# A change to a kernel

A Trainium2 kernel in raw Bass. Each change is traced through the code before it is run; then its result is given, and at the end why.

## The inputs

From the reference program:

~~~python
D_MODEL = 2048
BATCH = 1
SEQ = 256
DEPTH = 2
DEC_BATCH = 1
DEC_SEQ = 32
PAST_LEN = 256
CHUNK = 64
N_MIXERS = 2
N_LRU_LAYERS = (DEPTH + 1) // 2
N_POOL_LAYERS = DEPTH // 2
D_RNN = D_MODEL
LRU_HEADS = 8
LRU_BLOCK = D_RNN // LRU_HEADS
CONV_WIDTH = 4
LRU_C = 8.0
POOL_WINDOWS = (2, 4, 8, 16)
POOL_GROUPS = 4
POOL_GROUP_DIM = D_MODEL // POOL_GROUPS
POOL_STATE = max(POOL_WINDOWS) - 1
MOE_GROUPS = 4
MOE_EXPERTS_PER_GROUP = 4
N_EXPERTS = MOE_GROUPS * MOE_EXPERTS_PER_GROUP
MOE_TOP_K = 2
D_EXPERT = 512
DEEPNORM_ALPHA = (2.0 * DEPTH) ** 0.25
DEEPNORM_BETA = (8.0 * DEPTH) ** -0.25
LN_EPS = 1e-5
kernel_name = "hawk_pool_hmoe_stream_step"
F32 = jnp.float32
~~~

The reference program's inputs, by name, type and shape:

~~~text
x_prompt: float32 [1, 256, 2048]
x_sample: float32 [1, 32, 2048]
state_lru_h: float32 [1, 1, 2048]
state_lru_conv: float32 [1, 1, 3, 2048]
state_pool: float32 [1, 1, 15, 2048]
lru_w_in: float32 [1, 2048, 4096]
lru_conv_w: float32 [1, 4, 2048]
lru_conv_b: float32 [1, 2048]
lru_w_a: float32 [1, 8, 256, 256]
lru_b_a: float32 [1, 8, 256]
lru_w_x: float32 [1, 8, 256, 256]
lru_b_x: float32 [1, 8, 256]
lru_lambda: float32 [1, 2048]
lru_w_out: float32 [1, 2048, 2048]
pool_w: float32 [1, 4, 512, 512]
pool_scale: float32 [1, 2048]
ln_g: float32 [2, 2, 2048]
ln_b: float32 [2, 2, 2048]
moe_router_g_w: float32 [2, 2048, 4]
moe_router_g_b: float32 [2, 4]
moe_router_e_w: float32 [2, 2048, 16]
moe_router_e_b: float32 [2, 16]
moe_w_gate_up: float32 [2, 16, 2048, 1024]
moe_w_down: float32 [2, 16, 512, 2048]
~~~

## The kernel

This version passes the check below. Parts that the changes do not touch are left out, as marked.

~~~python
import numpy as np
import concourse.bass as bass
# ... lines 3 to 8 stand in the diff
AX = mybir.AxisListType
D = 2048
KD = D // 128
TP, TS = 256, 32
T = TP + TS
TILES = [(0, 128), (128, 128), (256, 32)]
HEADS = 8
CW = 4
TG = TP + TS + CW - 1
SEAM = TP + CW - 2
UX = TG + CW - 1
NG, NE = 4, 4
FE = 512
KF = FE // 128
# ... lines 23 to 28 stand in the diff
SLOT0 = 4
C_OUT = 3 * HEADS
# ... lines 31 to 41 stand in the diff
def dmas_of(n):
    return 2 if n < C_OUT and n % 3 == 2 else 1
def ready_at(n):
# ... lines 45 to 50 stand in the diff
    def start(self, i, per):
        self.i, self.per, self.n = i, per, 0
    def __call__(self, ins):
        self.n += 1
        ins.then_inc(self.sem, 1)
# ... lines 56 to 58 left out
def encoder_step(nc, A, O):
    ctx = ExitStack()
    with ctx:
        def sb(name, shape, dt=F32):
            return ctx.enter_context(nc.sbuf_tensor(name, shape, dt))
        def sem(name):
# ... lines 65 to 73 stand in the diff
        ident = sb("ident", [128, 128])
        ones = sb("ones", [128, 128])
        onesd = sb("onesd", [128, 128])
        before = sb("before", [128, 128])
        iota_i = sb("iota_i", [128, 128], I32)
# ... lines 79 to 85 stand in the diff
        half_bx = sb("half_bx", [128, KD])
# ... lines 87 to 100 left out
        gate4 = sb("gate4", [128, 3, 4])
# ... lines 102 to 110 left out
        slotno = sb("slotno", [128, 3, 1])
        route_f = sb("route_f", [128, 8])
        route_i = sb("route_i", [1, 2, 8], I32)
        ps = ctx.enter_context(nc.psum_tensor("ps", [128, 8, 512], F32))
        def carve(tensor, at, *shape):
            n = int(np.prod(shape))
            v = tensor[:, at:at + n]
# ... lines 118 to 148 stand in the diff
        lam_exp = sem("lam_exp")
        vself = sem("vself")
        tr_full = [sem(f"tr_full{i}") for i in range(4)]
# ... lines 152 to 164 left out
        var_ready = [sem(f"var_ready{i}") for i in range(4)]
# ... lines 166 to 172 stand in the diff
        ex_out = [sem(f"ex_out{i}") for i in two]
# ... lines 174 to 187 stand in the diff
        cst_done, cstT_full, cstT_ready = sem("cst_done"), sem("cstT_full"), sem("cstT_ready")
        pst_full, pst_copied = sem("pst_full"), sem("pst_copied")
        pext_ready, pool_diff = sem("pext_ready"), sem("pool_diff")
        out_st, out_y = sem("out_st"), sem("out_y")
# ... lines 192 to 198 left out
        def ring_at(n):
            return ring[:, slot_of(n), :]
        block = ctx.enter_context(nc.Block())
        @block.sync
        def _(eng):
# ... lines 204 to 207 left out
            def lru_head(h, hh, it):
                for j in range(3):
# ... lines 210 to 219 left out
                    else:
                        if it is not None:
                            need = eng.snap(it * 6 + (n - NSLOT + 1))
                            eng.wait_ge(chunks_done, need)
                        for a, w in enumerate((w_a, w_x)):
                            src = w[bass.ds(h * (256 * 256), 256 * 256)]\
                                .rearrange("(k p j) -> p k j", k=2, p=128)
                            eng.dma_start(dst[:, a * 512:(a + 1) * 512].rearrange("p (k j) -> p k j", k=2), src)\
                               .then_inc(ring_ready[slot_of(n)], 16)
# ... lines 229 to 234 left out
            for i in range(N_OUT):
                n = C_OUT + i
                eng.wait_ge(chunks_done, n - NSLOT + 1)
                eng.dma_start(ring_at(n).rearrange("p (k c) -> p k c", c=256), w_out[:, :, i * 256:(i + 1) * 256])\
# ... lines 239 to 250 stand in the diff
                        n += 1
            extra = 0
            for l, base in enumerate((C_MOE0, C_MOE1)):
# ... lines 254 to 261 stand in the diff
                    window_loads(l, eng.snap(w + 0), eng.snap(w + extra), base)
                eng.wait_ge(route_ready[l], 1)
                n_win = eng.value_load(route_i[0:1, l, 0:1], min_val=NG, max_val=NG + MORE)
                with eng.If(n_win > NG):
                    with eng.Fori(NG, n_win) as w:
# ... lines 267 to 270 left out
                if l == 0:
                    extra = eng.snap(n_win - NG)
# ... lines 273 to 279 left out
        def _(eng):
            eng.memset(ident[:, :], 0.0).then_inc(consts, 1)
            eng.memset(before[:, :], 1.0).then_inc(consts, 1)
            eng.memset(ones[:, :], 1.0).then_inc(consts, 1)
            eng.memset(onesd[:, :], 1.0 / D).then_inc(consts, 1)
            eng.wait_ge(consts, 4)
            eng.affine_select(out=ident[:, :], in_=ident[:, :], compare_op=ALU.not_equal, fill=1.0, base=0,
                              pattern=[[-1, 128]], channel_multiplier=1).then_inc(consts, 1)
# ... lines 288 to 299 stand in the diff
            rows(V_CW, A["lru_conv_w"].rearrange("l w (b p) -> (l w b) p", p=128))
            rows(V_CB, A["lru_conv_b"].rearrange("l (b p) -> (l b) p", p=128))
# ... lines 302 to 304 left out
            rows(V_LNG, A["ln_g"].rearrange("l j (b p) -> (l j b) p", p=128))
            rows(V_LNB, A["ln_b"].rearrange("l j (b p) -> (l j b) p", p=128))
# ... lines 307 to 320 stand in the diff
                        continue
                    i, q = n // 4, n % 4
                    t0, m = TILES[i]
                    eng.wait_ge(tr_full[which], n + 1)
# ... lines 325 to 327 left out
                    else:
# ... lines 329 to 344 stand in the diff
            eng.activation(mark[0:1, 31:32], tiny[0:1, 0:1], ACT.Copy).then_inc(ri_read, 1)
            with eng.Fori(0, HEADS // 2) as it:
                for hh in range(2):
                    h = it * 2 + hh
                    eng.wait_ge(chunks_done, it * 6 + (3 * hh + 1))
# ... lines 350 to 354 left out
                    eng.wait_ge(chunks_done, it * 6 + (3 * hh + 2))
                    eng.wait_ge(head_done, it * 2 + (hh + 1))
                    eng.activation(GS[:, :, 0:T], ps[:, 2:4, 0:T], ACT.Square).then_inc(gsq_ready, 1)
# ... lines 358 to 395 left out
            def moe(l):
# ... lines 397 to 402 left out
                if l == 0:
                    eng.wait_ge(cstT_full, 1)
                    eng.activation(cstT[:, :], ps[:, 2, 0:128], ACT.Copy).then_inc(cstT_ready, 1)
# ... lines 406 to 408 left out
                    for j, o in enumerate(dst):
                        eng.dma_start(o.rearrange("(b p) -> b p", p=128), cstT[j:128:8, :]).then_inc(out_st, 16)
# ... lines 411 to 432 stand in the diff
                if l == 0:
                    act_extra.append(eng.snap(n_win - NG))
            act_extra = []
# ... lines 436 to 449 stand in the diff
            layer_norm(3, 3)
            evacuate_x(3, False, range(12))
            eng.wait_ge(out_st, 160)
        @block.tensor
# ... lines 454 to 464 stand in the diff
                    t0, m = TILES[i]
                    if to_feature and q == 0:
                        eng.wait_ge(x_in[i], 16)
                    if n >= 4 and which in (0, 3):
                        eng.wait_ge((tr_act if n % 2 == 0 else tr_dve)[which], (n - 4) // 2 + 1)
                    elif n >= 4:
                        eng.wait_ge(tr_act[which], n - 3)
                    for b in range(4):
                        k = 4 * q + b
                        if to_feature:
                            last = nc.tensor.transpose(ps[:, 4 + n % 4, b * 128:b * 128 + m],
                                                       xtok[0:m, i, k * 128:(k + 1) * 128], ident[0:m, 0:m])
                        else:
# ... lines 478 to 495 stand in the diff
            with eng.Fori(0, HEADS // 2) as it:
                for hh in range(2):
                    for j in range(2):
                        n = 3 * hh + j
                        eng.wait_ge(ring_ready[slot_of(n)], it * (16 * dmas_of(n)) + ready_at(n))
                        if j == 1:
                            eng.wait_ge(gelu_done, it * 2 + (hh + 1))
                        wv = ring_at(n).rearrange("p (k c) -> p k c", c=256)
                        for b in range(2):
                            if j == 0:
                                eng.wait_ge(u_copied, it * 4 + (2 * hh + b + 1))
                            for k in range(KD):
                                last = mm(ps[:, 2 * j + b, 0:T], wv[:, k, b * 128:(b + 1) * 128], xT[:, k, :],
# ... lines 509 to 522 left out
            for i in range(N_OUT):
# ... lines 524 to 527 left out
                wv = ring_at(n).rearrange("p (k c) -> p k c", c=256)
                for b in range(2):
                    for k in range(KD):
                        last = mm(ps[:, (2 * i + b) % 6, 0:T], wv[:, k, b * 128:(b + 1) * 128], yT[:, k, :],
                                  start=(k == 0), stop=(k == KD - 1))
                last.then_inc(chunks_done, 1)
            def layer_norm(n):
                for k in range(KD):
                    eng.wait_ge(sq_ready[n], k + 1)
                    mm(ps[:, 6, 0:T], onesd[:, :], sq[:, k % 2, :], start=(k == 0), stop=(k == KD - 1))\
                        .then_inc(sq_used[n], 1)
# ... lines 539 to 544 stand in the diff
                    for k in range(KD):
                        if i == 0:
                            eng.wait_ge(x_ready[2 * l], k + 1)
                        last = mm(o, xT[:, k, t0:t0 + m], wrT[:, l, :, k], start=False, stop=(k == KD - 1))
                last.then_inc(lg_done[l], 1)
# ... lines 550 to 555 left out
                for j in range(3):
                    last = mm(ps[:, 1, 16:20], ones[:, :], Gh[:, j, :], start=(j == 0), stop=(j == 2))
                last.then_inc(cnt_done[l], 1)
                transpose_x(1 + l, False, range(4, 12))
                if l == 0:
                    eng.wait_ge(cst_done, 1)
# ... lines 562 to 632 stand in the diff
                    pe_extra.append(eng.snap(n_win - NG))
            pe_extra = []
            layer_norm(0)
# ... lines 636 to 649 stand in the diff
                eng.wait_ge(pool_diff, g + 1)
                eng.wait_ge(ring_ready[slot_of(n)], pe_extra[0] * 64 + ready_at(n))
                wv = ring_at(n)[:, 0:2048].rearrange("p (k j) -> p k j", k=4)
                if g >= 1:
                    eng.wait_ge(z_ready[2], 4 * g)
                for b in range(4):
                    for k in range(4):
# ... lines 657 to 663 stand in the diff
            eng.wait_ge(x_ready[3], KD)
            transpose_x(3, False)
        @block.vector
        def _(eng):
            V = nc.vector
            link = SelfOrder(eng, vself)
            TS_, TT_, STT = V.tensor_scalar, V.tensor_tensor, V.scalar_tensor_tensor
# ... lines 671 to 685 left out
            def signal(s, n=1):
                marks.append(0)
                c = len(marks)
                V.memset(mark[0:1, c:c + 1], 0.0).then_inc(s, n)
# ... lines 690 to 700 left out
            signal(uext_free, 1)
            signal(gelu_done, 1)
# ... lines 703 to 712 stand in the diff
            TS_(half_bx[:, :], prmT[:, V_BX * KD:(V_BX + 1) * KD], 0.5, None, ALU.mult)
# ... lines 714 to 803 left out
            def moe(l):
# ... lines 805 to 868 left out
                for x in range(MORE):
                    link(TS_(t4[:, :], mbase[:, :], float(x), None, ALU.is_le))
                    link(TT_(t4[:, :], t4[:, :], gidx[:, :], ALU.mult))
# ... lines 872 to 914 stand in the diff
                eng.wait_ge(zall[1 + 2 * l], 1)
# ... lines 916 to 924 stand in the diff
                    STT(z[:, k, :], ps[:, b, 0:T], prmT[:, c:c + 1], z[:, k, :], ALU.mult, ALU.add)\
# ... lines 926 to 931 left out
            eng.wait_ge(x_ready[1], KD)
            Ls = PW + TP
            for g in range(NG):
                win = 2 << g
# ... lines 936 to 942 stand in the diff
# ... lines 943 to 966 left out
_INS = ["x_prompt", "x_sample", "state_lru_h", "state_lru_conv", "state_pool", "lru_w_in", "lru_conv_w", "lru_conv_b",
        "lru_w_a", "lru_b_a", "lru_w_x", "lru_b_x", "lru_lambda", "lru_w_out", "pool_w", "pool_scale", "ln_g", "ln_b",
        "moe_router_g_w", "moe_router_g_b", "moe_router_e_w", "moe_router_e_b", "moe_w_gate_up", "moe_w_down"]
_OUTS = [("y_prompt", (1, TP, D)), ("y_sample", (1, TS, D)), ("lru_h_prompt", (1, 1, D)),
# ... lines 971 to 977 left out
    A = {name: nc.dram_tensor(f"in_{name}", arrays[f"in_{name}"].shape, F32, kind="ExternalInput").ap() for name in _INS}
    O = {name: nc.dram_tensor(f"out_{name}", shape, F32, kind="ExternalOutput").ap() for name, shape in _OUTS}
# ... lines 980 to 982 left out
~~~

## The check

Each version is built for the chip and then run in the instruction-level simulator with its race detector on. The run must end, and the outputs must be finite and agree with the reference within bounds. A version can fail by a data race, a semaphore race, a deadlock, NaN or inf, wrong values, a read of memory that it has not written, or a refusal by the build. The simulator fills memory that was never written with NaN and refuses most reads of bytes that still belong to an earlier tile. The race detector takes semaphore waits and drains, with what follows from them, as order. Queue order serves between TensorE's matmuls and transposes, except in the row-tile case below; on another engine it does not order a compute instruction's write after an earlier compute instruction's read, whatever the distance. It also counts as data races, when nothing orders them, two engines on one PSUM bank and 32-partition quadrant, reads included; two matmuls from different row tiles of one tiling mode into one bank and quadrant; and two Pool instructions in which different Q7 cores both read or both write the same 16 partitions, the cores being counted from each operand's start partition. A wait on an engine's compute instruction covers its earlier compute instructions. Most reads of SBUF or PSUM bytes last written under another tensor's name are refused, padding included.

## Change 1, to the kernel above

~~~diff
--- before.py
+++ after.py
@@ -3,6 +3,7 @@
 from concourse import mybir
 from contextlib import ExitStack
 F32 = mybir.dt.float32
+F32R = mybir.dt.float32r
 I32 = mybir.dt.int32
 ALU = mybir.AluOpType
 ACT = mybir.ActivationFunctionType
@@ -23,6 +24,7 @@
 W = 96
 MORE = T // (W + 1)
 PW = 15
+PT = TS + PW
 ALPHA = 4.0 ** 0.25
 EPS = 1e-5
 NSLOT, SLOT = 6, 4096
@@ -31,11 +33,19 @@
 N_OUT = 8
 C_MOE0 = C_OUT + N_OUT
 PER_WIN = 24
+DN_WIN = 8
 C_POOL = C_MOE0 + NG * PER_WIN
 C_MOE1 = C_POOL + NG
-GU_DONE = [4, 8, 14, 20]
-DN_DONE = [10, 16, 22, 24]
+DONE_MOE0 = C_MOE0
+DONE_POOL = DONE_MOE0 + NG * DN_WIN
+DONE_MOE1 = DONE_POOL + NG
+NPART, PART = 4, 512
+PARTS_CHUNK = SLOT // PART
+PARTS_GU = 4 * PARTS_CHUNK
+PARTS_WIN = NE * PARTS_GU
 WINDOW_ORDER = [("gu", 0), ("gu", 1), ("dn", 0), ("gu", 2), ("dn", 1), ("gu", 3), ("dn", 2), ("dn", 3)]
+KINDS = [kind for kind, e in WINDOW_ORDER for _ in range(4 if kind == "gu" else 2)]
+WINDOW_POS = {we: sum(4 if k == "gu" else 2 for k, _ in WINDOW_ORDER[:i]) for i, we in enumerate(WINDOW_ORDER)}
 V_CW, V_CB, V_BA, V_BX, V_LAM, V_LNG, V_LNB, V_SCALE, V_H0, V_CONV0 = 0, 4, 5, 6, 7, 8, 12, 16, 17, 18
 def slot_of(n):
     return (n + SLOT0) % NSLOT
@@ -45,6 +55,7 @@
     return 16 * sum(dmas_of(m) for m in range(n % NSLOT, n + 1, NSLOT))
 LRU_LINKS = 28
 MOE_LINKS = 5
+CREDIT = 16
 class SelfOrder:
     def __init__(self, eng, sem):
         self.eng, self.sem, self.n, self.i, self.per = eng, sem, 0, None, 0
@@ -65,9 +76,9 @@
             return ctx.enter_context(nc.semaphore(name))
         ring = sb("ring", [128, NSLOT, SLOT])
         xT = sb("xT", [128, KD, T])
-        z = sb("z", [128, KD, T])
+        z = xT
         xtok = sb("xtok", [128, 3, D])
-        arena = sb("arena", [128, 7616])
+        arena = sb("arena", [128, 4096])
         prmT = sb("prmT", [128, 24 * KD])
         wrT = sb("wrT", [128, 2, 20, KD])
         brow = sb("brow", [1, 2, 20])
@@ -79,7 +90,7 @@
         iota_f = sb("iota_f", [128, 128])
         valid = sb("valid", [128, 3, 1])
         rcount = sb("rcount", [128, 16])
-        poolpre = sb("poolpre", [128, KD, PW])
+        poolpre = sb("poolpre", [128, PW, KD])
         cst = sb("cst", [128, KD, 8])
         cstT = sb("cstT", [128, 128])
         half_ba = sb("half_ba", [128, KD])
@@ -118,31 +129,35 @@
             names = " ".join("abc"[:len(shape)])
             kw = {"abc"[i]: s for i, s in enumerate(shape[1:], 1)}
             return v.rearrange(f"p ({names}) -> p {names}", **kw) if len(shape) > 1 else v
-        xg = carve(arena, 0, KD, W)
-        osb = carve(arena, 1536, D)
-        act = [carve(arena, 3584 + 384 * i, KF, W) for i in range(2)]
-        th = carve(arena, 4352, KF * W)
-        P = carve(arena, 5120, 3, W)
-        S = carve(arena, 5408, T)
-        gbc = carve(arena, 5696, NE, W)
-        grep = arena[:, 6080:7616].rearrange("p (i e c) -> p i e c", i=3, e=NE)
+        whi = sb("whi", [128, NPART, PART], F32R)
+        wlo = sb("wlo", [128, NPART, PART], F32R)
+        xhi = sb("xhi", [128, KD, W], F32R)
+        xlo = sb("xlo", [128, KD, W], F32R)
+        osb = carve(arena, 0, D)
+        act = [carve(arena, 2048 + 384 * i, KF, W) for i in range(2)]
+        th = carve(arena, 2816, FE)
+        P = carve(arena, 3328, 3, W)
+        S = carve(arena, 3616, T)
+        gslot = carve(arena, 3904, NE)
         prow = carve(sq[:, :, :].rearrange("p a t -> p (a t)"), 0, 3, 128)
-        wrow = [(arena[0:16, l * 2560:l * 2560 + 512].rearrange("k (p g) -> k p g", g=4),
-                 arena[0:16, l * 2560 + 512:(l + 1) * 2560].rearrange("k (p g) -> k p g", g=16)) for l in range(2)]
-        pstrow = arena[0:PW, 5120:5120 + D]
-        prow_out = arena[0:PW, 0:2 * D].rearrange("r (s d) -> r s d", s=2)
-        zf = z[:, :, :].rearrange("p k t -> p (k t)")
-        UC, GG, GS, TR, TX, AA, TL = [carve(zf, i * 2 * TG, 2, TG) for i in range(7)]
+        xTf = xT[:, :, :].rearrange("p k t -> p (k t)")
+        wbase = [arena, xTf]
+        wrow = [(b[0:16, 0:512].rearrange("k (p g) -> k p g", g=4),
+                 b[0:16, 512:2560].rearrange("k (p g) -> k p g", g=16)) for b in wbase]
+        pstrow = arena[0:120, 2560:2816].rearrange("r (a p) -> r a p", a=2)
+        prow_out = arena[0:PT, 0:D]
+        UC, GG, GS, TR, TX, AA, TL = [carve(arena, i * 2 * TG, 2, TG) for i in range(7)]
         xtf = xtok[:, :, :].rearrange("p i d -> p (i d)")
         yT = carve(xtf, 0, KD, T)
         PX = PW + TP + PW + TS
         pext, pa, pb = [carve(xtf, i * 4 * PX, 4, PX) for i in range(3)]
         pdiff = [carve(xtf, 12 * PX + i * 4 * T, 4, T) for i in range(2)]
         x_in = [sem(f"x_in{i}") for i in range(3)]
-        prm_in, wr_in, pst_in = sem("prm_in"), sem("wr_in"), sem("pst_in")
+        prm_in, wr_in, pst_in, brow_in = sem("prm_in"), sem("wr_in"), sem("pst_in"), sem("brow_in")
         consts = sem("consts")
         ring_ready = [sem(f"ring_ready{i}") for i in range(NSLOT)]
         chunks_done = sem("chunks_done")
+        hi_ready, lo_ready, parts_used = sem("hi_ready"), sem("lo_ready"), sem("parts_used")
         init_tr = sem("init_tr")
         init_cp = sem("init_cp")
         derived = sem("derived")
@@ -166,7 +181,7 @@
         std_ready = [sem(f"std_ready{i}") for i in range(4)]
         norm_q = [sem(f"norm_q{i}") for i in range(4)]
         x_ready = [sem(f"x_ready{i}") for i in range(4)]
-        ax_ready = [sem(f"ax_ready{i}") for i in range(3)]
+        ax_ready = [sem(f"ax_ready{i}") for i in range(2)]
         two = range(2)
         lg_done = [sem(f"lg_done{i}") for i in two]
         ex_in = [sem(f"ex_in{i}") for i in two]
@@ -174,14 +189,13 @@
         oh_ready = [sem(f"oh_ready{i}") for i in two]
         cnt_done = [sem(f"cnt_done{i}") for i in two]
         route_ready = [sem(f"route_ready{i}") for i in two]
-        grep_ready = [sem(f"grep_ready{i}") for i in two]
         P_ready = [sem(f"P_ready{i}") for i in two]
         aux_full = [sem(f"aux_full{i}") for i in two]
         aux_act = [sem(f"aux_act{i}") for i in two]
         aux_dve = [sem(f"aux_dve{i}") for i in two]
         th_ready = [sem(f"th_ready{i}") for i in two]
-        gu_free = [sem(f"gu_free{i}") for i in two]
-        act_ready = [sem(f"act_ready{i}") for i in two]
+        gated = [sem(f"gated{i}") for i in two]
+        xhi_ready = [sem(f"xhi_ready{i}") for i in two]
         o_act = [sem(f"o_act{i}") for i in two]
         o_dve = [sem(f"o_dve{i}") for i in two]
         vmoe = [sem(f"vmoe{i}") for i in two]
@@ -239,12 +253,22 @@
                    .then_inc(ring_ready[slot_of(n)], 16)
             def window_loads(l, group, seq, base):
                 n = base
+                done = DONE_MOE0 if l == 0 else DONE_MOE1
                 for kind, e in WINDOW_ORDER:
                     for c in range(4 if kind == "gu" else 2):
                         w, per_expert, k = (gu_w[l], D * 2 * FE, 4) if kind == "gu" else (dn_w[l], FE * D, 2)
                         at = eng.snap(group * (NE * per_expert) + (e * per_expert + c * 128 * SLOT))
-                        need = eng.snap(seq * PER_WIN + (n - NSLOT + 1))
-                        eng.wait_ge(chunks_done, need)
+                        p = n - base
+                        last = (p - NSLOT) % PER_WIN
+                        before_w = 0 if p >= NSLOT else 1
+                        upto = KINDS[:last + 1]
+                        dn_need = eng.snap(seq * DN_WIN + (done + upto.count("dn") - before_w * DN_WIN))
+                        lo_need = eng.snap(seq * PARTS_WIN + (l * NG * PARTS_WIN + CREDIT + PARTS_CHUNK *
+                                           (upto.count("gu") - before_w * KINDS.count("gu"))))
+                        if KINDS[last] == "dn" or before_w:
+                            eng.wait_ge(chunks_done, dn_need)
+                        if KINDS[last] == "gu":
+                            eng.wait_ge(lo_ready, lo_need)
                         src = w[bass.ds(at, 128 * SLOT)].rearrange("(k p f) -> p k f", k=k, p=128)
                         dst = ring_at(n).rearrange("p (k f) -> p k f", k=k)
                         eng.dma_start(dst, src).then_inc(ring_ready[slot_of(n)], 16)
@@ -254,8 +278,12 @@
                 if l == 1:
                     for g in range(NG):
                         n = C_POOL + g
-                        need = eng.snap(extra * PER_WIN + (n - NSLOT + 1))
-                        eng.wait_ge(chunks_done, need)
+                        if g < 2:
+                            lo_need = eng.snap(extra * PARTS_WIN + (CREDIT + NG * PARTS_WIN - (1 - g) * PARTS_CHUNK))
+                            eng.wait_ge(lo_ready, lo_need)
+                        else:
+                            need = eng.snap(extra * DN_WIN + (DONE_POOL - 4 + (g - 1)))
+                            eng.wait_ge(chunks_done, need)
                         eng.dma_start(ring_at(n)[:, 0:2048].rearrange("p (k j) -> p k j", k=4), pool_w[g])\
                            .then_inc(ring_ready[slot_of(n)], 16)
                 with eng.Fori(0, NG) as w:
@@ -288,12 +316,20 @@
             eng.affine_select(out=before[:, :], in_=before[:, :], compare_op=ALU.is_gt, fill=0.0, base=0,
                               pattern=[[1, 128]], channel_multiplier=-1).then_inc(consts, 1)
             eng.iota(iota_i[:, :], pattern=[[1, 128]], base=0, channel_multiplier=0).then_inc(consts, 1)
-            for n in range(3):
+            for l in two:
+                eng.wait_ge(tr_full[1 + l], 12)
                 for k in range(KD):
-                    eng.wait_ge(x_ready[n], k + 1)
-                    eng.tensor_scalar(z[:, k, :], xT[:, k, :], ALPHA, None, ALU.mult).then_inc(ax_ready[n], 1)
+                    eng.tensor_scalar(xT[:, k, :], xT[:, k, :], ALPHA, None, ALU.mult).then_inc(ax_ready[l], 1)
         @block.scalar
         def _(eng):
+            for l in two:
+                eng.dma_start(wbase[l][0:16, 0:512],
+                              A["moe_router_g_w"][l].rearrange("(k p) g -> k (p g)", p=128)).then_inc(wr_in, 16)
+                eng.dma_start(wbase[l][0:16, 512:2560],
+                              A["moe_router_e_w"][l].rearrange("(k p) g -> k (p g)", p=128)).then_inc(wr_in, 16)
+            prows = A["state_pool"][0, 0].rearrange("r (k p) -> (r k) p", p=128)
+            for a in range(2):
+                eng.dma_start(pstrow[:, a, :], prows[a * 120:(a + 1) * 120, :]).then_inc(pst_in, 16)
             def rows(v, src):
                 r0, q = (v % 8) * KD, v // 8
                 eng.dma_start(prow[r0:r0 + src.shape[0], q, :], src).then_inc(prm_in, 16)
@@ -307,14 +343,6 @@
             rows(V_SCALE, A["pool_scale"].rearrange("l (b p) -> (l b) p", p=128))
             rows(V_H0, A["state_lru_h"].rearrange("l n (b p) -> (l n b) p", p=128))
             rows(V_CONV0, A["state_lru_conv"].rearrange("l n w (b p) -> (l n w b) p", p=128))
-            for l in two:
-                eng.dma_start(arena[0:16, l * 2560:l * 2560 + 512],
-                              A["moe_router_g_w"][l].rearrange("(k p) g -> k (p g)", p=128)).then_inc(wr_in, 16)
-                eng.dma_start(arena[0:16, l * 2560 + 512:(l + 1) * 2560],
-                              A["moe_router_e_w"][l].rearrange("(k p) g -> k (p g)", p=128)).then_inc(wr_in, 16)
-                eng.dma_start(brow[0:1, l, 0:4], A["moe_router_g_b"][l:l + 1, :]).then_inc(wr_in, 16)
-                eng.dma_start(brow[0:1, l, 4:20], A["moe_router_e_b"][l:l + 1, :]).then_inc(wr_in, 16)
-            eng.dma_start(pstrow, A["state_pool"][0, 0]).then_inc(pst_in, 16)
             def evacuate_x(which, to_feature, part):
                 for n in part:
                     if n % 2 and which in (0, 3):
@@ -329,16 +357,19 @@
                         o = xtok[0:m, i, q * 512:(q + 1) * 512]
                         s = ps[0:m, 4 + n % 4, :]
                     eng.activation(o, s, ACT.Copy).then_inc(tr_act[which], 1)
-            eng.wait_ge(init_tr, 1)
+            for l in two:
+                eng.dma_start(brow[0:1, l, 0:4], A["moe_router_g_b"][l:l + 1, :]).then_inc(brow_in, 16)
+                eng.dma_start(brow[0:1, l, 4:20], A["moe_router_e_b"][l:l + 1, :]).then_inc(brow_in, 16)
+            for l in two:
+                eng.wait_ge(init_tr, 1 + l)
+                eng.activation(wrT[:, l, :, :].rearrange("p j k -> p (j k)"), ps[:, 1 + l, 0:320], ACT.Copy)\
+                   .then_inc(init_cp, 1)
+            eng.wait_ge(init_tr, 3)
+            eng.activation(poolpre[:, :, :].rearrange("p r k -> p (r k)"), ps[:, 3, 0:KD * PW], ACT.Copy)\
+               .then_inc(init_cp, 1)
+            eng.wait_ge(init_tr, 4)
             eng.activation(prmT[:, 0:336], ps[:, 0, 0:336], ACT.Copy).then_inc(init_cp, 1)
             evacuate_x(0, True, range(12))
-            for l in two:
-                eng.wait_ge(init_tr, 2 + l)
-                eng.activation(wrT[:, l, :, :].rearrange("p j k -> p (j k)"), ps[:, 1 + l, 0:320], ACT.Copy)\
-                   .then_inc(init_cp, 1)
-            eng.wait_ge(init_tr, 4)
-            eng.activation(poolpre[:, :, :].rearrange("p k r -> p (k r)"), ps[:, 3, 0:KD * PW], ACT.Copy)\
-               .then_inc(init_cp, 1)
             eng.wait_ge(derived, 1)
             eng.activation(sp[1][:, :], sp[0][:, :], ACT.Exp, scale=-1.0).then_inc(lam_exp, 1)
             eng.activation(mark[0:1, 30:31], tiny[0:1, 0:1], ACT.Copy).then_inc(u_copied, 2)
@@ -411,22 +442,40 @@
                 eng.wait_ge(route_ready[l], 1)
                 n_win = eng.value_load(route_i[0:1, l, 0:1], min_val=NG, max_val=NG + MORE)
                 base = C_MOE0 if l == 0 else C_MOE1
+                done = DONE_MOE0 if l == 0 else DONE_MOE1
                 with eng.Fori(0, n_win) as w:
                     seq = w if l == 0 else w + act_extra[0]
-                    eng.wait_ge(aux_full[l], w * 22 + 1)
+                    def high_parts(e, part):
+                        n0 = base + WINDOW_POS["gu", e]
+                        for q in part:
+                            n, at = n0 + q // PARTS_CHUNK, q % PARTS_CHUNK
+                            if at == 0:
+                                eng.wait_ge(ring_ready[slot_of(n)], seq * 64 + ready_at(n))
+                            eng.wait_ge(parts_used, seq * PARTS_WIN + ((l * NG + 0) * PARTS_WIN + e * PARTS_GU + q + 1))
+                            eng.activation(whi[:, q % NPART, :], ring_at(n)[:, at * PART:(at + 1) * PART], ACT.Copy)\
+                               .then_inc(hi_ready, 1)
+                    def transposed(e):
+                        eng.wait_ge(aux_full[l], w * 26 + (7 + e))
+                        eng.activation(act[e % 2][:, :, :].rearrange("p f w -> p (f w)"), ps[:, 6 + e % 2, 0:KF * W],
+                                       ACT.Copy).then_inc(aux_act[l], 1)
+                    high_parts(0, range(NPART))
+                    eng.wait_ge(aux_full[l], w * 26 + 1)
                     eng.activation(S[0:W, :], ps[0:W, 6, 0:T], ACT.Copy).then_inc(aux_act[l], 1)
-                    eng.wait_ge(aux_full[l], w * 22 + 2)
-                    eng.activation(gbc[:, :, :], ps[:, 7, 0:NE * W].rearrange("p (e w) -> p e w", e=NE), ACT.Copy,
-                                   scale=0.5).then_inc(aux_act[l], 1)
+                    eng.wait_ge(aux_full[l], w * 26 + 2)
+                    eng.activation(gslot[0:W, :], ps[0:W, 7, 0:NE], ACT.Copy, scale=0.5).then_inc(aux_act[l], 1)
                     for q in range(4):
-                        eng.wait_ge(aux_full[l], w * 22 + (3 + q))
-                        eng.activation(xg[:, 4 * q:4 * q + 4, :],
+                        eng.wait_ge(aux_full[l], w * 26 + (3 + q))
+                        eng.activation(xhi[:, 4 * q:4 * q + 4, :],
                                        ps[:, 6 + q % 2, 0:4 * W].rearrange("p (k w) -> p k w", k=4), ACT.Copy)\
-                           .then_inc(aux_act[l], 1)
+                           .then_inc(xhi_ready[l], 1)
                     for e in range(NE):
-                        eng.wait_ge(chunks_done, seq * PER_WIN + (base + GU_DONE[e]))
-                        eng.activation(th[:, :], ps[:, 0, 0:KF * W], ACT.Tanh, scale=0.5).then_inc(th_ready[l], 1)
-                    eng.wait_ge(chunks_done, seq * PER_WIN + (base + DN_DONE[3]))
+                        high_parts(e, range(NPART if e == 0 else 0, PARTS_GU))
+                        if e >= 1:
+                            transposed(e - 1)
+                        eng.wait_ge(parts_used, seq * PARTS_WIN + (l * NG * PARTS_WIN + NPART + (e + 1) * PARTS_GU))
+                        eng.activation(th[0:W, :], ps[0:W, 0, :], ACT.Tanh, scale=0.5).then_inc(th_ready[l], 1)
+                    transposed(3)
+                    eng.wait_ge(chunks_done, seq * DN_WIN + (done + DN_WIN))
                     for b in range(2):
                         last = eng.activation(osb[0:W, b * 512:(b + 1) * 512], ps[0:W, 2 + b, :], ACT.Copy)
                     last.then_inc(o_act[l], 1)
@@ -436,14 +485,13 @@
             layer_norm(0, 0)
             moe(0)
             layer_norm(1, 1)
-            for n in range(8):
-                s, q = n // 4, n % 4
-                eng.wait_ge(pst_full, n + 1)
-                eng.activation(prow_out[:, s, q * 512:(q + 1) * 512], ps[0:PW, 4 + n % 4, :], ACT.Copy)\
+            for q in range(4):
+                eng.wait_ge(pst_full, q + 1)
+                eng.activation(prow_out[:, q * 512:(q + 1) * 512], ps[0:PT, 4 + q, :], ACT.Copy)\
                    .then_inc(pst_copied, 1)
-            eng.wait_ge(pst_copied, 8)
-            eng.dma_start(O["pool_prompt"][0, 0], prow_out[:, 0, :]).then_inc(out_st, 16)
-            eng.dma_start(O["pool_sample"][0, 0], prow_out[:, 1, :]).then_inc(out_st, 16)
+            eng.wait_ge(pst_copied, 4)
+            eng.dma_start(O["pool_prompt"][0, 0], prow_out[0:PW, :]).then_inc(out_st, 16)
+            eng.dma_start(O["pool_sample"][0, 0], prow_out[TS:PT, :]).then_inc(out_st, 16)
             layer_norm(2, 2)
             eng.wait_ge(out_st, 160)
             moe(1)
@@ -454,11 +502,6 @@
         def _(eng):
             mm = nc.tensor.matmul
             eng.wait_ge(consts, 7)
-            eng.wait_ge(prm_in, 160)
-            for q in range(3):
-                r = 128 if q < 2 else 80
-                last = nc.tensor.transpose(ps[:, 0, q * 128:q * 128 + r], prow[0:r, q, :], ident[0:r, 0:r])
-            last.then_inc(init_tr, 1)
             def transpose_x(which, to_feature, part=range(12)):
                 for n in part:
                     i, q = n // 4, n % 4
@@ -478,18 +521,22 @@
                             last = nc.tensor.transpose(ps[0:m, 4 + n % 4, b * 128:(b + 1) * 128],
                                                        xT[:, k, t0:t0 + m], ident[:, :])
                     last.then_inc(tr_full[which], 1)
-            transpose_x(0, True)
-            eng.wait_ge(wr_in, 128)
+            eng.wait_ge(wr_in, 64)
             for l in two:
                 for j in range(20):
                     src = wrow[l][0][:, :, j] if j < 4 else wrow[l][1][:, :, j - 4]
                     last = nc.tensor.transpose(ps[:, 1 + l, j * 16:(j + 1) * 16], src, ident[0:16, 0:16])
                 last.then_inc(init_tr, 1)
-            eng.wait_ge(pst_in, 16)
-            for k in range(KD):
-                last = nc.tensor.transpose(ps[:, 3, k * PW:(k + 1) * PW], pstrow[:, k * 128:(k + 1) * 128],
-                                           ident[0:PW, 0:PW])
+            eng.wait_ge(pst_in, 32)
+            for a in range(2):
+                last = nc.tensor.transpose(ps[:, 3, a * 120:(a + 1) * 120], pstrow[:, a, :], ident[0:120, 0:120])
             last.then_inc(init_tr, 1)
+            eng.wait_ge(prm_in, 160)
+            for q in range(3):
+                r = 128 if q < 2 else 80
+                last = nc.tensor.transpose(ps[:, 0, q * 128:q * 128 + r], prow[0:r, q, :], ident[0:r, 0:r])
+            last.then_inc(init_tr, 1)
+            transpose_x(0, True)
             eng.wait_ge(tr_act[0], 6)
             eng.wait_ge(tr_dve[0], 6)
             eng.wait_ge(init_cp, 4)
@@ -539,6 +586,8 @@
                 eng.wait_ge(zsum_ready[n], 1)
                 mm(ps[:, 7, 0:T], onesd[:, :], zsum[:, :], start=True, stop=True).then_inc(stat_done[n], 1)
             def moe(l):
+                if l == 0:
+                    eng.wait_ge(brow_in, 64)
                 for i, (t0, m) in enumerate(TILES):
                     o = ps[0:m, 0, i * 32:i * 32 + 20]
                     mm(o, ones[0:1, 0:m], brow[0:1, l, :], start=True, stop=False)
@@ -562,71 +611,90 @@
                     nc.tensor.transpose(ps[:, 2, 0:128], cst[:, :, :].rearrange("p b j -> p (b j)"), ident[:, :])\
                         .then_inc(cstT_full, 1)
                 base = C_MOE0 if l == 0 else C_MOE1
-                eng.wait_ge(grep_ready[l], 1)
                 eng.wait_ge(tr_act[1 + l], 12)
                 eng.wait_ge(route_ready[l], 1)
                 n_win = eng.value_load(route_i[0:1, l, 0:1], min_val=NG, max_val=NG + MORE)
                 with eng.Fori(0, n_win) as w:
                     seq = w if l == 0 else w + pe_extra[0]
+                    def gate_up(e, chunks):
+                        if chunks[0] == 0:
+                            eng.wait_ge(gated[l], w * 4 + (e + 1))
+                        for c in chunks:
+                            if e == 0:
+                                eng.wait_ge(aux_dve[l], w * 20 + (3 + c))
+                            for q in range(c * PARTS_CHUNK, (c + 1) * PARTS_CHUNK):
+                                k, half, buf = q // 2, q % 2, q % NPART
+                                eng.wait_ge(lo_ready, seq * PARTS_WIN + (l * NG * PARTS_WIN + CREDIT + e * PARTS_GU + q + 1))
+                                o = ps[0:W, half, :]
+                                mm(o, xhi[:, k, :], whi[:, buf, :], start=(k == 0), stop=False)
+                                mm(o, xlo[:, k, :], whi[:, buf, :], start=False, stop=False)
+                                mm(o, xhi[:, k, :], wlo[:, buf, :], start=False, stop=(k == KD - 1))\
+                                    .then_inc(parts_used, 1)
+                    def transpose_act(e):
+                        eng.wait_ge(gated[l], w * 4 + (e + 2))
+                        if e < 2:
+                            eng.wait_ge(aux_dve[l], w * 20 + (5 + e))
+                        else:
+                            eng.wait_ge(aux_act[l], w * 6 + (1 + e))
+                        for f in range(KF):
+                            last = nc.tensor.transpose(ps[:, 6 + e % 2, f * W:(f + 1) * W],
+                                                       th[0:W, f * 128:(f + 1) * 128], ident[0:W, 0:W])
+                        last.then_inc(aux_full[l], 1)
+                    def down(e, chunks):
+                        if chunks[0] == 0:
+                            eng.wait_ge(aux_act[l], w * 6 + (3 + e))
+                            if e == 0:
+                                eng.wait_ge(o_act[l], w + 1)
+                                eng.wait_ge(o_dve[l], w + 1)
+                        for c in chunks:
+                            n = base + WINDOW_POS["dn", e] + c
+                            eng.wait_ge(ring_ready[slot_of(n)], seq * 64 + ready_at(n))
+                            wv = ring_at(n).rearrange("p (k f) -> p k f", k=2)
+                            for kk in range(2):
+                                for j in range(4):
+                                    last = mm(ps[0:W, 2 + j, :], act[e % 2][:, 2 * c + kk, :],
+                                              wv[:, kk, j * 512:(j + 1) * 512],
+                                              start=(e == 0 and c == 0 and kk == 0),
+                                              stop=(e == 3 and c == 1 and kk == 1))
+                            last.then_inc(chunks_done, 1)
                     eng.wait_ge(P_ready[l], w + 1)
-                    eng.wait_ge(aux_dve[l], w * 16 + 1)
+                    eng.wait_ge(aux_dve[l], w * 20 + 1)
                     for i, (t0, m) in enumerate(TILES):
                         last = nc.tensor.transpose(ps[0:W, 6, t0:t0 + m], P[0:m, i, :], ident[0:m, 0:m])
                     last.then_inc(aux_full[l], 1)
-                    eng.wait_ge(aux_dve[l], w * 16 + 2)
-                    for e in range(NE):
-                        for i in range(3):
-                            last = mm(ps[:, 7, e * W:(e + 1) * W], grep[:, i, e, :], P[:, i, :],
-                                      start=(i == 0), stop=(i == 2))
+                    eng.wait_ge(aux_dve[l], w * 20 + 2)
+                    for i in range(3):
+                        last = mm(ps[0:W, 7, 0:NE], P[:, i, :], gate4[:, i, :], start=(i == 0), stop=(i == 2))
                     last.then_inc(aux_full[l], 1)
                     for q in range(4):
-                        eng.wait_ge(aux_act[l], w * 6 + (1 + q))
+                        if q < 2:
+                            eng.wait_ge(aux_act[l], w * 6 + (1 + q))
+                        else:
+                            eng.wait_ge(aux_dve[l], w * 20 + (1 + q))
                         for b in range(4):
                             k = 4 * q + b
                             for i in range(3):
                                 last = mm(ps[:, 6 + q % 2, b * W:(b + 1) * W], xtok[:, i, k * 128:(k + 1) * 128],
                                           P[:, i, :], start=(i == 0), stop=(i == 2))
                         last.then_inc(aux_full[l], 1)
-                    n = base
-                    for kind, e in WINDOW_ORDER:
-                        if kind == "gu":
-                            eng.wait_ge(gu_free[l], w * 4 + (e + 1))
-                            for c in range(4):
-                                if e == 0:
-                                    eng.wait_ge(aux_act[l], w * 6 + (3 + c))
-                                eng.wait_ge(ring_ready[slot_of(n)], seq * 64 + ready_at(n))
-                                wv = ring_at(n).rearrange("p (k f) -> p k f", k=4)
-                                for f in range(8):
-                                    for kk in range(4):
-                                        last = mm(ps[:, f // 4, (f % 4) * W:(f % 4 + 1) * W],
-                                                  wv[:, kk, f * 128:(f + 1) * 128], xg[:, 4 * c + kk, :],
-                                                  start=(c == 0 and kk == 0 and f % 4 == 0),
-                                                  stop=(c == 3 and kk == 3), skip_group_check=True)
-                                last.then_inc(chunks_done, 1)
-                                n += 1
-                        else:
-                            eng.wait_ge(act_ready[l], w * 4 + (e + 1))
-                            if e == 0:
-                                eng.wait_ge(o_act[l], w + 1)
-                                eng.wait_ge(o_dve[l], w + 1)
-                            for c in range(2):
-                                eng.wait_ge(ring_ready[slot_of(n)], seq * 64 + ready_at(n))
-                                wv = ring_at(n).rearrange("p (k f) -> p k f", k=2)
-                                for kk in range(2):
-                                    for j in range(4):
-                                        last = mm(ps[0:W, 2 + j, :], act[e % 2][:, 2 * c + kk, :],
-                                                  wv[:, kk, j * 512:(j + 1) * 512],
-                                                  start=(e == 0 and c == 0 and kk == 0),
-                                                  stop=(e == 3 and c == 1 and kk == 1))
-                                last.then_inc(chunks_done, 1)
-                                n += 1
+                    gate_up(0, range(4))
+                    for e in range(3):
+                        gate_up(e + 1, range(3))
+                        transpose_act(e)
+                        gate_up(e + 1, range(3, 4))
+                        if e < 2:
+                            down(e, range(2))
+                    down(2, range(1))
+                    transpose_act(3)
+                    down(2, range(1, 2))
+                    down(3, range(2))
                     eng.wait_ge(o_act[l], w + 2)
                     eng.wait_ge(o_dve[l], w + 2)
                     for j in range(KD):
                         if j < 2:
                             eng.wait_ge(aux_act[l], w * 6 + (5 + j))
                         else:
-                            eng.wait_ge(aux_dve[l], w * 16 + (j + 1))
+                            eng.wait_ge(aux_dve[l], w * 20 + (5 + j))
                         mm(ps[:, 6 + j % 2, 0:T], osb[0:W, j * 128:(j + 1) * 128], S[0:W, :], start=True, stop=True)\
                             .then_inc(aux_full[l], 1)
                 if l == 0:
@@ -636,14 +704,10 @@
             moe(0)
             layer_norm(1)
             eng.wait_ge(x_ready[1], KD)
-            for n in range(8):
-                s, q = n // 4, n % 4
-                t0 = (TP if s == 0 else T) - PW
-                if n >= 4:
-                    eng.wait_ge(pst_copied, n - 3)
+            for q in range(4):
                 for b in range(4):
-                    last = nc.tensor.transpose(ps[0:PW, 4 + n % 4, b * 128:(b + 1) * 128],
-                                               xT[:, 4 * q + b, t0:t0 + PW], ident[:, :])
+                    last = nc.tensor.transpose(ps[0:PT, 4 + q, b * 128:(b + 1) * 128], xT[:, 4 * q + b, T - PT:T],
+                                               ident[:, :])
                 last.then_inc(pst_full, 1)
             for g in range(NG):
                 n = C_POOL + g
@@ -657,7 +721,7 @@
                         last = mm(ps[:, b, 0:T], wv[:, k, b * 128:(b + 1) * 128], pdiff[g % 2][:, k, :],
                                   start=(k == 0), stop=(k == 3))
                 last.then_inc(chunks_done, 1)
-            eng.wait_ge(pst_copied, 8)
+            eng.wait_ge(pst_copied, 4)
             layer_norm(2)
             moe(1)
             layer_norm(3)
@@ -703,10 +767,12 @@
             signal(head_done, 1)
             for l in two:
                 signal(aux_dve[l], 2)
-                signal(gu_free[l], 1)
+                signal(gated[l], 1)
                 signal(o_act[l], 1)
                 signal(o_dve[l], 1)
-            eng.wait_ge(init_cp, 1)
+            signal(lo_ready, CREDIT)
+            signal(parts_used, NPART)
+            eng.wait_ge(init_cp, 4)
             lam = prmT[:, V_LAM * KD:(V_LAM + 1) * KD]
             STT(sp[0][:, :], lam, -1.0, lam, ALU.mult, ALU.max).then_inc(derived, 1)
             TS_(half_ba[:, :], prmT[:, V_BA * KD:(V_BA + 1) * KD], 0.5, None, ALU.mult)
@@ -872,43 +938,49 @@
                     link(STT(t4[:, :], more[:, :], float(x), t4[:, :], ALU.is_gt, ALU.mult))
                     link(V.tensor_reduce(route_f[:, 1 + x:2 + x], t4[:, :], AX.X, ALU.add))
                 V.tensor_copy(route_i[0:1, l, :], route_f[0:1, :]).then_inc(route_ready[l], 1)
-                for i in range(3):
-                    for e in range(NE):
-                        ins = TS_(grep[:, i, e, :], ones[:, :], gate4[:, i, e:e + 1], None, ALU.mult)
-                ins.then_inc(grep_ready[l], 1)
-                eng.wait_ge(ax_ready[2 * l], KD)
+                def one_hot():
+                    for i in range(3):
+                        ins = TS_(P[:, i, :], iota_f[:, 0:W], slotno[:, i, :], None, ALU.is_equal)
+                    return ins.then_inc(P_ready[l], 1)
+                one_hot()
+                eng.wait_ge(ax_ready[l], KD)
                 eng.wait_ge(route_ready[l], 1)
                 n_win = eng.value_load(route_i[0:1, l, 0:1], min_val=NG, max_val=NG + MORE)
                 base = C_MOE0 if l == 0 else C_MOE1
+                done = DONE_MOE0 if l == 0 else DONE_MOE1
                 with eng.Fori(0, n_win) as w:
                     seq = w if l == 0 else w + dve_extra[0]
                     lk = SelfOrder(eng, vmoe[l])
                     lk.start(w, MOE_LINKS)
-                    eng.wait_ge(chunks_done, seq * PER_WIN + (base - PER_WIN + 1))
-                    for i in range(3):
-                        ins = TS_(P[:, i, :], iota_f[:, 0:W], slotno[:, i, :], None, ALU.is_equal)
-                    ins.then_inc(P_ready[l], 1)
-                    eng.wait_ge(P_ready[l], w + 1)
-                    lk(TS_(slotno[:, :, :], slotno[:, :, :], -float(W), None, ALU.add))
+                    def low_parts(e, part):
+                        n0 = base + WINDOW_POS["gu", e]
+                        for q in part:
+                            n, at = n0 + q // PARTS_CHUNK, q % PARTS_CHUNK
+                            eng.wait_ge(hi_ready, seq * PARTS_WIN + (l * NG * PARTS_WIN + e * PARTS_GU + q + 1))
+                            TT_(wlo[:, q % NPART, :], ring_at(n)[:, at * PART:(at + 1) * PART],
+                                whi[:, q % NPART, :].bitcast(F32), ALU.subtract).then_inc(lo_ready, 1)
+                    low_parts(0, range(NPART))
+                    for q in range(4):
+                        eng.wait_ge(xhi_ready[l], w * 4 + (q + 1))
+                        TT_(xlo[:, 4 * q:4 * q + 4, :], ps[:, 6 + q % 2, 0:4 * W].rearrange("p (k w) -> p k w", k=4),
+                            xhi[:, 4 * q:4 * q + 4, :].bitcast(F32), ALU.subtract).then_inc(aux_dve[l], 1)
                     for e in range(NE):
+                        low_parts(e, range(NPART if e == 0 else 0, PARTS_GU))
                         eng.wait_ge(th_ready[l], w * 4 + (e + 1))
-                        prev = DN_DONE[e - 2] if e >= 2 else DN_DONE[e + 2] - PER_WIN
-                        eng.wait_ge(chunks_done, seq * PER_WIN + (base + prev))
-                        a = act[e % 2]
-                        af = a.rearrange("p f w -> p (f w)")
-                        lk(STT(af, th[:, :], 1.0, ps[:, 0, 0:KF * W], ALU.add, ALU.mult))
-                        TT_(af, af, ps[:, 1, 0:KF * W], ALU.mult).then_inc(gu_free[l], 1)
-                        eng.wait_ge(gu_free[l], w * 4 + (e + 2))
+                        lk(STT(th[0:W, :], th[0:W, :], 1.0, ps[0:W, 0, :], ALU.add, ALU.mult))
                         if e == 0:
                             eng.wait_ge(aux_act[l], w * 6 + 2)
-                        TT_(a, a,
-                            gbc[:, e, :].unsqueeze(1).to_broadcast([128, KF, W]), ALU.mult).then_inc(act_ready[l], 1)
-                    eng.wait_ge(chunks_done, seq * PER_WIN + (base + DN_DONE[3]))
+                        STT(th[0:W, :], th[0:W, :], gslot[0:W, e:e + 1], ps[0:W, 1, :], ALU.mult, ALU.mult)\
+                            .then_inc(gated[l], 1)
+                    lk(TS_(slotno[:, :, :], slotno[:, :, :], -float(W), None, ALU.add))
+                    one_hot()
+                    eng.wait_ge(P_ready[l], w + 2)
+                    eng.wait_ge(chunks_done, seq * DN_WIN + (done + DN_WIN))
                     for b in range(2, 4):
                         ins = V.tensor_copy(osb[0:W, b * 512:(b + 1) * 512], ps[0:W, 2 + b, :])
                     ins.then_inc(o_dve[l], 1)
                     for j in range(KD):
-                        eng.wait_ge(aux_full[l], w * 22 + (7 + j))
+                        eng.wait_ge(aux_full[l], w * 26 + (11 + j))
                         TT_(z[:, j, :], z[:, j, :], ps[:, 6 + j % 2, 0:T], ALU.add).then_inc(aux_dve[l], 1)
                     lk.check()
                 signal(zall[1 + 2 * l], 1)
@@ -916,9 +988,8 @@
                 if l == 0:
                     dve_extra.append(eng.snap(n_win - NG))
             def pool_add(g, extra):
-                if g == 0:
-                    eng.wait_ge(ax_ready[1], KD)
-                eng.wait_ge(chunks_done, extra * PER_WIN + (C_POOL + g + 1))
+                link(TS_(z[:, 4 * g:4 * g + 4, :], xT[:, 4 * g:4 * g + 4, :], ALPHA, None, ALU.mult))
+                eng.wait_ge(chunks_done, extra * DN_WIN + (DONE_POOL + g + 1))
                 for b in range(4):
                     k = 4 * g + b
                     c = V_SCALE * KD + k
@@ -936,7 +1007,7 @@
                 blk = slice(4 * g, 4 * g + 4)
                 V.memset(pext[:, :, 0:PW], 0.0)
                 V.tensor_copy(pext[:, :, PW:Ls], xT[:, blk, 0:TP])
-                V.tensor_copy(pext[:, :, Ls:Ls + PW], poolpre[:, blk, :])
+                V.tensor_copy(pext[:, :, Ls:Ls + PW], poolpre[:, :, blk].rearrange("p r k -> p k r"))
                 link(V.tensor_copy(pext[:, :, Ls + PW:PX], xT[:, blk, TP:T]))
                 src = pext
                 for j in range(g + 1):
~~~

### Trace

1. Hunks, in order.
- Constants: F32R, PT=47, DN_WIN=8, DONE_*, part counts (PARTS_GU=32, PARTS_WIN=128), KINDS, WINDOW_POS, CREDIT=16.
- Tensors: `z = xT`; arena 7616 to 4096; poolpre becomes [128,15,16]; whi, wlo, xhi, xlo are added in F32R; LRU scratch moves from z to arena; wrow, pstrow and prow_out move.
- Semaphores: brow_in, hi_ready, lo_ready, parts_used, gated and xhi_ready are new; grep_ready, gu_free and act_ready go; ax_ready shrinks to 2.
- Sync: ring reuse waits on chunks_done for dn chunks and lo_ready for gu chunks.
- Pool: scales xT in place after `tr_full[1 + l]`.
- ACT: start-up DMAs and copies reordered; the window makes whi, S, gslot, xhi, tanh, act; pst copies drop to 4.
- PE: start-up reordered; three F32R products per part; th transposed; pst transposes of 47 columns.
- DVE: initial signals, low parts, gating, one_hot moved, in-place `pool_add`, a rearranged poolpre read.

2. Space and carving. Out: z 18432 bytes and arena 14080. In: 8192+8192+6144+6144=28672. The total falls by 3840 bytes per partition. LRU scratch is 7*2*291=4074, within 4096. act ends at 2816, th at 3328, P at 3616, S at 3904, gslot at 3908. These are disjoint.

3. Start-up. wrow[1] lies in xT. Is it overwritten too early? ACT waits `init_tr` 4 before `evacuate_x`, and DVE waits `init_cp` 4 before LRU work; the PE row transposes precede both. Counts: wr_in 4*16=64, pst_in 32, brow_in 64, all met only in full. pstrow row r*16+k lands in column r*16+k, which matches poolpre [r,k] and the `"p r k -> p k r"` read.

4. Ring reuse, layer 0, seq 0. p=0: last=18, 15 gu and 4 dn up to it, before_w=1. dn_need=32+4-8=28, while the slot's previous chunk 26 needs 27. lo_need=16-8=8, met by the credit. p=2 gives 29, p=5 gives 32. At seq 1, p=0 asks lo_ready 136, which is part 120, the end of position 18. Pool loads: g=0 and 1 ask 520 and 528 plus extra*128; g=2 and 3 ask 61 and 62. Layer 1: p=0 asks 64, at or above the 63 of position 22; p=2 asks 65, the first pool chunk. All free the right slot, since PE reads whi/wlo rather than the ring for gu.

5. Part pipeline. parts_used starts at 4, and part q asks q+1, meaning q-4 was consumed. DVE asks hi_ready q+1; PE asks lo_ready 16+q+1. Part 0, part 31 and the first part of e=1 (33) fit. Could ACT block itself? In e=1, parts 28 to 31 need PE to pass `transpose_act(0)`, which asks gated 2 and aux_dve 5. DVE gives gated after tanh 0, which ACT issued earlier, and 2+3 xlo subtractions give 5. No cycle there.

6. Window counts. aux_full: 1+1+4+4+16=26; DVE asks 11+j for the adds. aux_act: 2+4=6. aux_dve: 4+16=20, with 2 initial; j=2 asks 7, which is 2+4+1. Gather q=2 asks 3, the first xlo read. Bank 6 for e=2 asks aux_act 3, the first act copy. Every bank 6/7 rewrite is held behind its reader. ACT and DVE read one gather bank in turn through xhi_ready.

7. Operands. `STT(th..., gslot[0:W, e:e+1], ps[0:W, 1, :])` has one PSUM tensor input, as the Trainium skill's PSUM page requires. xhi and whi share F32R, are written as F32R, and are bitcast to F32 for subtraction. Gate outputs are [96,512], one bank each. Product order q//2, q%2 matches the chunk's k by 1024 layout.

8. P and slotno. The first `one_hot()` now precedes the route_ready wait. The `link` calls on t4 come between, and a link waits on its own instruction, covering earlier writes. At a window's end, DVE has waited xhi_ready 4, after PE's last read of P. Rewriting slotno follows that chain as well; MOE_LINKS stays 4+1=5.

9. Aliased xT in the MoE. Pool writes after twelve transposes; PE's router matmuls are issued earlier and a wait on a later PE instruction covers them. DVE adds wait `ax_ready[l], KD`. This holds.

10. Aliased xT in the pool layer. PE, after `eng.wait_ge(x_ready[1], KD)`, runs `nc.tensor.transpose(ps[0:PT, 4 + q, ...], xT[:, 4 * q + b, T - PT:T], ...)`, reading blocks 0..15, columns 241..287. DVE, after the same `x_ready[1]`, builds pext from xT and later calls `pool_add`. Its first instruction is now `link(TS_(z[:, 4 * g:4 * g + 4, :], xT[...], ALPHA, ...))`, a write of xT blocks 0..3, all columns, for g=0. The wait on `chunks_done ... DONE_POOL + g + 1` stands after it. What orders PE's q=0 reads before that write?

11. Candidates. x_ready[1] releases both sides and orders neither after the other. pst_full is awaited by ACT in the printed code, pst_copied by ACT and PE. The link waits only for DVE itself. pool_diff runs from DVE to PE, the wrong direction. The chunks_done wait would cover the transposes, being on a later PE instruction, but it follows the write. For g=1, the wait in `pool_add(0)` has already covered them, so only g=0 is open.

12. Lines 943 to 966 are left out, and a wait there cannot be excluded. PE's `z_ready[2], 4 * g` before product g=1 means `pool_add(0)` must run before that product, so no later pool product can supply the order. Product 0 could, if a pdiff reuse wait came first; that needs the third difference to precede `pool_add(0)`, which nothing printed shows. Before the change z was another tensor, so a write here did not touch what the transposes read. As printed, the write and read are unordered, although engines are independent and, as the architecture overview of the Trainium skill says, meet only through semaphores.

13. Other pool pieces. Rows 0..14 are tokens 241..255 and rows 32..46 are 273..287, so both state outputs are right. prow_out is guarded by `out_st` 160 before moe(1).

14. Weighing. The part pipeline, credits and counts close. The one open place is DVE's in-place ALPHA scaling of xT blocks 0..3 against the PE state transposes of the same bytes. The detector goes by semaphores, so likely timing in favour of PE does not help. The forecast is a data race in the pool layer, with the reserve that an unseen wait could order it.

Verdict before the run: it fails with a data race (chance of passing: 24 in 100).

### Result

The version failed with a data race.

~~~text
RaceCondition: Single-core race (core 0)
WRITE(xT) without proper synchronization with prior op READ(xT) which is PE instruction #3205, but this WRITE is only synchronized with PE instructions through #3204.
Prior Instruction I-4725 :  PE Matmult wait:S[x_ready1]>=16 out=[dt.float32@ps_set+2048:[[4096, 47], [1, 128]]] in=[dt.float32@ident_set:[[128, 128], [1, 128]], dt.float32@xT_set+241:[[4608, 128], [1, 47]]] start_tensor_calc=True stop_tensor_calc=True is_transpose=True tile_size=(128, 64) tile_position=(0, 0) 
Current Instruction I-7546 : DVE TensorScalarPtr wait:S[pool_diff]>=2 out=[dt.float32@xT_set:[[4608, 128], [1, 1152]]] in=[dt.float32@xT_set:[[4608, 128], [1, 1152]], 1.4142135623730951] op0=AluOpType.mult reverse0=False op1=AluOpType.bypass reverse1=False apply_transpose=False is_tensor_scalar_addr=False is_scalar_tensor_tensor=False is_tensor_tensor_scan=False negate_second_output=False  update:S[vself]++1
~~~

## Trying a fix

Steps 10 to 12 found it. PE #3205, I-4725, is the first state transpose (bank 4, xT from column 241, 47 columns). I-7546 is the ALPHA scaling of blocks 0 to 3 in `pool_add(0)`; its `pool_diff` 2 wait leaves DVE synchronized with PE only through #3204.

~~~diff
--- before.py
+++ after.py
@@ -989,4 +989,5 @@
                     dve_extra.append(eng.snap(n_win - NG))
             def pool_add(g, extra):
+                eng.wait_ge(pst_full, g + 1)
                 link(TS_(z[:, 4 * g:4 * g + 4, :], xT[:, 4 * g:4 * g + 4, :], ALPHA, None, ALU.mult))
                 eng.wait_ge(chunks_done, extra * DN_WIN + (DONE_POOL + g + 1))
~~~

`pst_full` reaches g + 1 on the last of the transposes that read blocks 4g to 4g+3, exactly the blocks then scaled, so each write follows its PE reads. PE issues these transposes before any wait on `pool_diff`, so no cycle arises, and the later increments come from PE in order, as for the same wait on ACT. No count or space changes. The remaining risk is a fault in the second MoE layer that this stop hid; its ring counts recompute correctly. Chance of passing: 85 in 100.

The patched version passed the check.

The run confirms that the one added wait cures the race, and no later fault appeared; it was not run on a chip. For g=0 it orders the four blocks' reads before their scaling. For g of 1 to 3 the order already held through the `chunks_done` wait of `pool_add(0)`, so the wait repeats it. DVE's first scaling gives up its freedom to run before PE's first four state transposes. The in-place scaling stays.

## Why change 1 failed

The deciding rule is in the architecture overview of the Trainium skill: engines meet only through semaphores, and unsynchronised access to the same memory is a real hazard. In the passing kernel z was its own tensor and Pool did the scaling, only reading xT, so nothing wrote the bytes here. A chip could store scaled values in `pool_prompt` or `pool_sample`; DVE's earlier work makes a loss less likely.

The trace in hindsight. Steps 10 and 11 decided it and hold: the in-place scaling was set against PE's state transposes, with the `chunks_done` wait found behind the write and only g=0 open.

Step 12 rested on left-out lines. The message settles its doubt, since DVE was ordered with PE only up to the instruction before the read, so no left-out wait covered it. The patched version passed with that one wait added, and no second fault was named.

To carry over. When a separate accumulator is made an alias of its source, list every read of the source's old values, the writing engine's own included, and check that a wait, direct or through others, orders it before the first in-place write of the same bytes, rather than standing after that write.
